# A change to a kernel

A Trainium2 kernel in raw Bass. Each change is traced through the code before it is run; then its result is given, and at the end why.

## The inputs

From the reference program:

~~~python
D_MODEL = 1024
BATCH = 1
SEQ = 512
DEPTH = 2
DEC_BATCH = 8
DEC_SEQ = 8
PAST_LEN = 4096
PAGE_SIZE = 128
N_A_LAYERS = DEPTH // 2
N_B_LAYERS = DEPTH - N_A_LAYERS
D_RNN = D_MODEL
RG_BLOCKS = 8
RG_BLOCK_W = D_RNN // RG_BLOCKS
CONV_W = 4
RG_C = 8.0
HEAD_DIM = 64
N_HEADS = D_MODEL // HEAD_DIM
N_KV_HEADS = 4
GROUP = N_HEADS // N_KV_HEADS
WINDOW = 128
ROPE_THETA = 10000.0
N_KEYS = 128
N_EXPERTS = N_KEYS * N_KEYS
PEER_HEADS = 8
PEER_TOPK = 16
D_KEY = 256
PEER_CHUNK = 128
EPS = 1e-6
kernel_name = 'yoco_rglru_swa_sink_peer_step'
_drawn_inputs = setup_inputs
def setup_inputs(seed: int = 0) -> dict:
    key = jax.random.key(seed)
    ks = jax.random.split(key, 32)
    f32 = jnp.float32
    def nrm(k, shape, scale):
        return jax.random.normal(k, shape, f32) * scale
    def gain(k, shape):
        return 1.0 + 0.02 * jax.random.normal(k, shape, f32)
    na, nb = N_A_LAYERS, N_B_LAYERS
    a0 = jax.random.uniform(ks[10], (na, D_RNN), f32, 0.9, 0.999)
    return {
        'x_prompt': nrm(ks[0], (BATCH, SEQ, D_MODEL), 1.0),
        'x_sample': nrm(ks[1], (DEC_BATCH, DEC_SEQ, D_MODEL), 1.0),
        'state_conv': nrm(ks[2], (na, DEC_BATCH, CONV_W - 1, D_RNN), 1.0),
        'state_h': nrm(ks[3], (na, DEC_BATCH, D_RNN), 0.5),
        'cache_k': nrm(ks[4], (DEC_BATCH, WINDOW, N_KV_HEADS, HEAD_DIM), 1.0),
        'cache_v': nrm(ks[5], (DEC_BATCH, WINDOW, N_KV_HEADS, HEAD_DIM), 1.0),
        'rg_norm': gain(ks[6], (na, D_MODEL)),
        'rg_w_in': nrm(ks[7], (na, D_MODEL, 2 * D_RNN), D_MODEL ** -0.5),
        'rg_conv_w': nrm(ks[8], (na, CONV_W, D_RNN), CONV_W ** -0.5),
        'rg_conv_b': nrm(ks[9], (na, D_RNN), 0.02),
        'rg_wa': nrm(ks[11], (na, RG_BLOCKS, RG_BLOCK_W, RG_BLOCK_W), RG_BLOCK_W ** -0.5),
        'rg_ba': nrm(ks[12], (na, D_RNN), 0.02),
        'rg_wx': nrm(ks[13], (na, RG_BLOCKS, RG_BLOCK_W, RG_BLOCK_W), RG_BLOCK_W ** -0.5),
        'rg_bx': nrm(ks[14], (na, D_RNN), 0.02),
        'rg_lambda': jnp.log(a0) - jnp.log1p(-a0),
        'rg_w_out': nrm(ks[15], (na, D_RNN, D_MODEL), D_RNN ** -0.5),
        'kv_norm': gain(ks[16], (D_MODEL,)),
        'w_kv': nrm(ks[17], (D_MODEL, 2 * N_KV_HEADS * HEAD_DIM), D_MODEL ** -0.5),
        'attn_norm': gain(ks[18], (nb, D_MODEL)),
        'w_q': nrm(ks[19], (nb, D_MODEL, N_HEADS * HEAD_DIM), D_MODEL ** -0.5),
        'sinks': nrm(ks[20], (nb, N_HEADS), 1.0),
        'w_o': nrm(ks[21], (nb, N_HEADS * HEAD_DIM, D_MODEL), (N_HEADS * HEAD_DIM) ** -0.5),
        'ffn_norm': gain(ks[22], (DEPTH, D_MODEL)),
        'peer_wq': nrm(ks[23], (DEPTH, D_MODEL, PEER_HEADS * D_KEY), D_MODEL ** -0.5),
        'peer_subkeys': nrm(ks[24], (DEPTH, 2, N_KEYS, D_KEY // 2), (D_KEY // 2) ** -0.5),
        'peer_u': nrm(ks[25], (DEPTH, N_EXPERTS, D_MODEL), D_MODEL ** -0.5),
        'peer_v': nrm(ks[26], (DEPTH, N_EXPERTS, D_MODEL), 0.1),
        'final_norm': gain(ks[27], (D_MODEL,)),
    }
def setup_inputs(seed=0):
    import zlib
    import numpy as np
    out = dict(_drawn_inputs(seed))
    spreads = {}
    factors = {'rg_ba': 8.0,
     'rg_bx': 7.859,
     'kv_norm': 2.856,
     'attn_norm': 8.0,
     'sinks': 12.006,
     'ffn_norm': 5.47,
     'final_norm': 9.624}
    for name, (base, spread) in spreads.items():
        noise = np.random.default_rng([zlib.crc32(name.encode()), seed]).standard_normal(out[name].shape)
        drawn = base * np.exp(spread * noise) if base else spread * noise
        out[name] = __import__('jax').numpy.asarray(drawn.astype(out[name].dtype))
    for name, factor in factors.items():
        out[name] = (out[name] * factor).astype(out[name].dtype)
    return out
~~~

## The kernel

This version passes the check below. Parts that the changes do not touch are left out, as marked.

~~~python
from contextlib import ExitStack
import concourse.bass as bass
from concourse import mybir
F32 = mybir.dt.float32
F32R = mybir.dt.float32r
U32 = mybir.dt.uint32
ALU = mybir.AluOpType
ACT = mybir.ActivationFunctionType
X = mybir.AxisListType.X
P = 128
D = 1024
NC = D // P
# ... lines 13 to 18 left out
GRP = NH // NKV
WIN = 128
NQB = TP // WIN
PH, TOPK = 8, 16
KEYS = 128
DN = 384
ND = DN // P
# ... lines 26 to 28 left out
SMP = NB * TS
S0 = SMP
S1 = P
ROWS = 8
# ... lines 33 to 38 stand in the diff
C_MP = C_SIN + T
C_MS = C_MP + 2 * WIN
C_N = C_MS + WIN + TS
(N_RG, N_F0, N_KV, N_AT, N_F1, N_FIN) = (NC * i for i in range(6))
# ... lines 43 to 48 left out
P_SINK = P_H0 + NC * NB
P_SKS = P_SINK + NH
P_SK = P_SKS + 1
# ... lines 52 to 56 left out
        return w + 1
    if w in (W_A, W_X):
        return D_A + NC * (w - W_A + 1)
    return w + 1 + 2 * (NC - 1)
# ... lines 61 to 69 stand in the diff
DOTS_UP = 193
def groups_of(m):
    lo = min(int(max(0, m - GROUP0) * GROUPS_PER_TILE), DN // 4)
# ... lines 73 to 91 stand in the diff
def after(name, l, n):
    return PER_LAYER[name] * l + n
class Chain:
    def __init__(self, eng, sem):
        self.eng, self.sem, self.n = eng, sem, 0
    def did(self, ins):
        ins.then_inc(self.sem, 1)
        self.n += 1
    def settle(self):
        self.eng.wait_ge(self.sem, self.n)
class Span:
    def __init__(self, nc, at, end):
        self.nc, self.at, self.end = nc, at, end
    def take(self, name, shape, dt=F32):
        size = 4
        for n in shape[1:]:
            size *= n
        t = self.nc.alloc_sbuf_tensor_at(name, shape, dt, offset=self.at, align_bytes=32)
        self.at += -(-size // 32) * 32
        assert self.at <= self.end, (name, self.at, self.end)
        return t
SB_LO, SB_HI = 16512, 229344
def decoder(nc, xin, consts, params, wts, wv, stconv, kcT, kc, vc, uT, u, v,
            yT, convP, hOut, kNew, vNewP, vNewS, kKeep, vKeep, convS, gate_dram, s_dram):
    with ExitStack() as ctx:
        sems = {}
        def sem(name):
            if name not in sems:
                sems[name] = ctx.enter_context(nc.semaphore(name))
            return sems[name]
        ps = ctx.enter_context(nc.psum_tensor("ps", [P, 8, 512], F32))
# ... lines 123 to 128 left out
        mark = base.take("mark", [P, 1])
        raw_at = base.at
# ... lines 131 to 133 left out
        x_at = base.at
# ... lines 135 to 142 left out
        st = Span(nc, x_at, xn_at)
        ig = st.take("ig", [P, NC, T])
        dec = st.take("dec", [P, NC, T])
        st = Span(nc, free_at, SB_HI)
# ... lines 147 to 154 left out
        st = Span(nc, x_at, xn_at)
# ... lines 156 to 158 left out
        st = Span(nc, free_at, SB_HI)
# ... lines 160 to 164 left out
        rot_at = st.at
        rot = st.take("rot", [P, 2, T])
        rc = st.take("rc", [P, 2, T])
        wv_at = st.at
        wv_sb = st.take("wv_sb", [P, NC, NKV * HD])
        st = Span(nc, rot_at, wv_at)
        pss = st.take("pss", [P, NB, WIN + TS])
        pssT = st.take("pssT", [P, NB, P])
        st = Span(nc, wv_at, SB_HI)
# ... lines 174 to 177 left out
        st = Span(nc, free_at, SB_HI)
        rowsB = st.take("rowsB", [P, ROWS // 2, D])
        phid = st.take("phid", [P, S0 + S1])
        pick = st.take("pick", [P, S0 + S1], U32)
        pgate = st.take("pgate", [P, S0 + S1])
        sring = st.take("sring", [P, 4, 2, DN])
        slotT = st.take("slotT", [P, 3, DN])
        slot = st.take("slot", [P, 2, 3, P])
        exs = st.take("exs", [P, 2, PH])
        top_at = st.at
        sv = st.take("sv", [P, 4, 2 * PH, TOPK])
        si = st.take("si", [P, 4, 2 * PH, TOPK], U32)
        svS = st.take("svS", [P, PH, TOPK])
        siS = st.take("siS", [P, PH, TOPK], U32)
# ... lines 192 to 198 stand in the diff
        gblk = st.take("gblk", [P, 2, KEYS, GB])
        st = Span(nc, top_at, gblk_at)
        hotA = st.take("hotA", [P, HOTS, KEYS])
# ... lines 202 to 211 stand in the diff
        more_at = st.at
        raw2 = st.take("raw2", [P, 4, NC, P])
        low2 = Span(nc, more_at, SB_HI).take("low2", [P, 4, NC, P], F32R)
        rowsA = Span(nc, xn_at, free_at).take("rowsA", [P, ROWS // 2, D])
        st = Span(nc, x_at, xn_at)
        ytok = st.take("ytok", [P, ND, D])
# ... lines 218 to 241 left out
        keyP = ps[:, IOTA, KEYS:KEYS + 2 * PH * TOPK]
        sbP = ps[:, IOTA, KEYS + 2 * PH * TOPK:]
        block = ctx.enter_context(nc.Block())
        @block.sync
        def _(spq):
# ... lines 247 to 249 left out
            def load_weights(lo, hi):
                for w in range(lo, hi):
                    if w - 2 in (W_A, W_X):
                        spq.wait_ge(sem("tile_done"), tiles_made(w - 2))
                    elif w >= 2:
# ... lines 255 to 334 left out
        def _(pool):
# ... lines 336 to 339 left out
            def split_weights(lo, hi):
                for w in range(lo, hi):
# ... lines 342 to 354 left out
                    if W_PQ0 <= w < W_K or w >= W_PQ1:
                        pool.wait_ge(sem("qh_ready"), w + 1 - (W_PQ0 if w < W_K else W_PQ1 - 2 * PH))
# ... lines 357 to 362 left out
                    pool.wait_ge(sem("wh_ready"), n + 1 - (2 * PH if w >= W_K else 0))
# ... lines 364 to 379 left out
            def experts(l):
                k = 0
                for m in range(KEYS):
                    pool.wait_ge(sem("hi_ready"), after("hi_ready", l, m + 1))
                    pool.tensor_tensor(low[:, m % 4], raw[:, m % 4], high[:, (m + 2) % 3].bitcast(F32),
                                       ALU.subtract).then_inc(sem("lo_ready"), 1)
# ... lines 386 to 396 left out
        def _(act):
# ... lines 398 to 410 left out
            def high_weight(l, f):
# ... lines 412 to 414 left out
                act.activation(high[:, w % 2], raw[:, w % 2], ACT.Copy).then_inc(sem("qh_ready"), 1)
            def split_x(k):
                for c in range(NC):
                    act.wait_ge(sem("x_whole"), k * NC + c + 1)
                    act.activation(xh[:, c], xn[:, c], ACT.Copy).then_inc(sem("xh_ready"), 1)
            def rg_lru():
# ... lines 421 to 432 left out
                for f in range(NC):
# ... lines 434 to 436 left out
                    act.activation(xpre[:, f, CW - 1:CW - 1 + H2], ps[:, b, 0:H2], ACT.Copy)
                    act.activation(xpre[:, f, CW - 1 + H2:CW - 1 + TP], ps[:, b + 1, 0:TP - H2], ACT.Copy
                                   ).then_inc(sem("pre_copied"), 1)
                    act.activation(xpreS[:, f, :, CW - 1:],
                                   ps[:, b + 1, TP - H2:H2].rearrange("p (b s) -> p b s", b=NB),
                                   ACT.Copy).then_inc(sem("d_free"), 1)
                for k, (d0, dst, bias) in enumerate(((D_A, rg, P_BA), (D_X, ig, P_BX))):
# ... lines 444 to 458 left out
                    act.activation(rg[:, f], rg[:, f], ACT.Sqrt, scale=-1.0).then_inc(sem("mult_ready"), 1)
                split_x(X_OUT)
            def queries(l):
# ... lines 462 to 471 stand in the diff
                        high_weight(l, f + 2)
                    else:
                        high_tile(l, f + 2 - 2 * PH)
                    if f >= 6:
                        act.wait_ge(sem("sc_done"), after("sc_done", l, f - 5))
                        act.wait_ge(sem("ss_done"), after("ss_done", l, (f - 6) // 4 + 1))
                    act.activation(two(qT[:, f % 6]), halves(dbank(d0 + f)), ACT.Copy).then_inc(sem("d_free"), 1)
# ... lines 479 to 481 left out
                copy_scores(2 * PH - 1)
            def high_tile(l, m):
# ... lines 484 to 489 left out
                elif m:
                    act.wait_ge(sem("tile_done"), (D_K, D_N)[l] - 2 + m)
                act.activation(high[:, (m + 2) % 3], tile_raw(m), ACT.Copy).then_inc(sem("hi_ready"), 1)
            def hidden(l):
# ... lines 494 to 497 left out
                def copy_slots(t):
                    act.wait_ge(sem("turned"), after("turned", l, t + 1))
                    act.activation(slotT[:, :, t * P:(t + 1) * P],
                                   ps[:, TURN, 0:3 * P].rearrange("p (a t) -> p a t", a=3),
                                   ACT.Copy).then_inc(sem("slot_ready"), 1)
                def weigh_ones(g):
                    act.wait_ge(sem("ones_made"), after("ones_made", l, g + 1))
                    for i in range(4):
                        n, k = 4 * g + i, (4 * g + i) % HOTS
                        ins = act.activation(hotB[:, k], hotB[:, k], ACT.Copy, scale=slotT[:, 2, n:n + 1])
                    ins.then_inc(sem("hot"), 1)
                def copy_gates(g):
# ... lines 510 to 513 left out
                    act.activation(gblk[:, b % 2, :, g * 4 % GB:g * 4 % GB + 4],
                                   ps[:, 2 + g % 2, :].rearrange("p (t k) -> p k t", t=4),
                                   ACT.Copy).then_inc(sem("g_copied"), 1)
# ... lines 517 to 521 left out
                for m in range(KEYS):
# ... lines 523 to 528 left out
                    for g in groups_of(m + 1):
                        weigh_ones(g)
                    for g in groups_of(m):
                        copy_gates(g)
# ... lines 533 to 543 stand in the diff
                    if m == PHID0_AT:
                        act.wait_ge(sem("row_used"), after("row_used", l, S0))
                        act.activation(phid[:, 0:S0], phid[:, 0:S0], ACT.Gelu).then_inc(sem("phid_ready"), 1)
                    high_tile(l, m + 3)
# ... lines 548 to 551 left out
            def output(l):
                def high_hidden(n):
# ... lines 554 to 556 left out
                    act.activation(hh[:, n % 3], sring[:, n // 2 % 4, n % 2], ACT.Copy
# ... lines 558 to 560 left out
                for n in range(KEYS):
# ... lines 562 to 565 left out
                    if n == PHID1_AT:
                        act.wait_ge(sem("row_used"), after("row_used", l, S0 + S1))
                        act.activation(phid[:, S0:], phid[:, S0:], ACT.Gelu).then_inc(sem("phid_ready"), 1)
                act.wait_ge(sem("mm_done"), after("mm_done", l, 2 * KEYS))
                for c in (0, 2):
                    act.activation(ytok[:, c], wide(YC[c]), ACT.Copy).then_inc(sem("y_copied"), 1)
            def rope_shift(first_tile, n):
                for f in range(n):
# ... lines 574 to 577 left out
                    for q in range(4):
                        src = 32 * (q ^ 1)
                        ins = act.activation(two(rot[32 * q:32 * q + 32, d % 2]),
                                             ps[src:src + 32, dbank(d):dbank(d) + 2, 0:H2], ACT.Copy)
                    ins.then_inc(sem("rot_ready"), 1)
            def attention():
# ... lines 584 to 601 left out
                for u in range(NQB * NKV):
# ... lines 603 to 605 left out
                    act.activation(prT[:, u % 2].rearrange("p (b j) k -> p b (j k)", b=2), ps[:, 2:4, :],
                                   ACT.Copy).then_inc(sem("prT_ready"), 1)
# ... lines 608 to 614 left out
                act.activation(pssN[:, :, :].rearrange("p (b j) k -> p b (j k)", b=2), ps[0:TS, 6:8, :],
                               ACT.Copy).then_inc(sem("pssT_ready"), 1)
# ... lines 617 to 630 left out
        def _(dve):
# ... lines 632 to 662 left out
            def rg_lru():
# ... lines 664 to 667 left out
                dve.tensor_scalar(sp[:, 1], sp[:, 0], 1.0, None, ALU.add).then_inc(sem("softplus_step"), 1)
# ... lines 669 to 701 left out
                for f in range(NC):
                    dve.wait_ge(sem("d_free"), D_X + f + 1)
                    chain.did(dve.tensor_tensor(ig[:, f], ig[:, f], xc[:, f], ALU.mult))
                for f in range(NC):
                    dve.wait_ge(sem("dec_ready"), f + 1)
                    chain.did(dve.tensor_tensor(xn[:, f], dec[:, f], dec[:, f], ALU.mult))
# ... lines 708 to 710 left out
                chain.did(dve.tensor_tensor(ah0[:, :, :], starts,
                                            prm[:, P_H0:P_H0 + NC * NB].rearrange("p (c b) -> p c b", c=NC),
                                            ALU.mult))
                chain.settle()
                chain.did(dve.memset(starts, 0.0))
                for f in range(NC):
                    dve.wait_ge(sem("tanh_ready"), f + 1)
                    dve.scalar_tensor_tensor(rg[:, f], xn[:, f], 1.0, rg[:, f], ALU.add, ALU.mult
                                             ).then_inc(sem("m2_ready"), 1)
                lag = 4
                for f in range(NC + lag):
                    if f < NC:
                        dve.wait_ge(sem("mult_ready"), f + 1)
                        chain.did(dve.tensor_tensor(ig[:, f], ig[:, f], rg[:, f], ALU.mult))
                    if f >= lag:
                        low_half(X_OUT, f - lag)
                    if f < NC:
                        chain.settle()
                        chain.did(dve.tensor_tensor(bstarts[:, f], bstarts[:, f], ah0[:, f], ALU.add))
                        chain.settle()
                        dve.tensor_tensor_scan(rg[:, f], dec[:, f], ig[:, f], 0.0, ALU.mult, ALU.add
# ... lines 732 to 735 left out
                                rg[:, :, TP:T].rearrange("p c (b s) -> p c b s", b=NB)[:, :, :, TS - 1]
                                ).then_inc(sem("hlast_ready"), 1)
                add_residual(D_OUT)
                dve.wait_ge(sem("d_free"), D_PQ0)
# ... lines 740 to 763 stand in the diff
                best, at = svS[:, 2 * q:2 * q + 2], siS[:, 2 * q:2 * q + 2]
                dve.wait_ge(sem("ss_done"), after("ss_done", l, q + 1))
                for a in range(2):
                    chain.did(dve.max(best[:, a, 0:8], scores(a)))
                chain.settle()
                for a in range(2):
                    chain.did(dve.max_index(at[:, a, 0:8], best[:, a, 0:8], scores(a)))
                    chain.did(dve.match_replace(scS2[:, a], best[:, a, 0:8], scores(a), BIG))
                chain.settle()
                dve.memset(mark[:, :], 0.0).then_inc(sem("scS_read"), 1)
                for a in range(2):
                    chain.did(dve.max(best[:, a, 8:16], scS2[:, a]))
                chain.settle()
                for a in range(2):
                    chain.did(dve.max_index(at[:, a, 8:16], best[:, a, 8:16], scS2[:, a]))
                chain.settle()
            def experts(l):
                rows_done = 0
                def dots(n):
                    nonlocal rows_done
                    for k in range(rows_done, min(rows_done + n, GATH)):
                        c = k % (S0 + S1)
                        row = row_slot(k)
                        if k == S0 + S1:
                            dve.wait_ge(sem("phid_ready"), after("phid_ready", l, 1))
                            chain.did(dve.tensor_tensor(phid[:, 0:S0], phid[:, 0:S0], pgate[:, 0:S0], ALU.mult))
                            chain.settle()
                        if k == S0 + S1 + S0:
                            dve.wait_ge(sem("phid_ready"), after("phid_ready", l, 2))
                            chain.did(dve.tensor_tensor(phid[:, S0:], phid[:, S0:], pgate[:, S0:], ALU.mult))
                            dve.wait_ge(sem("row_used"), after("row_used", l, k))
                            chain.did(dve.tensor_copy(accS0[:, :], wide(ACC)))
                            chain.settle()
                        dve.wait_ge(sem(f"row_loaded{k % ROWS}"), 16 * (GATH // ROWS * l + k // ROWS + 1))
                        if k < S0 + S1:
                            if k == 0:
                                dve.wait_ge(sem("xs_done"), after("xs_done", l, 1))
                            dve.scalar_tensor_tensor(row, row, 1.0, wide(XS0 if k < S0 else XS1), ALU.mult, ALU.mult,
                                                     accum_out=phid[:, c:c + 1]).then_inc(sem("row_used"), 1)
                        elif c in (0, S0):
                            dve.tensor_scalar(wide(ACC), row, phid[:, c:c + 1], None, ALU.mult
                                              ).then_inc(sem("row_used"), 1)
                        else:
                            dve.wait_ge(sem("row_used"), after("row_used", l, k))
                            dve.scalar_tensor_tensor(wide(ACC), row, phid[:, c:c + 1], wide(ACC), ALU.mult, ALU.add
                                                     ).then_inc(sem("row_used"), 1)
                    rows_done = min(rows_done + max(n, 0), GATH)
# ... lines 811 to 826 stand in the diff
                        if g and h % 4 == 3:
                            dots(1)
                    chain.settle()
                    for h in range(nh):
                        chain.did(dve.max_index(ci[:, h, 0:8], cv[:, h, 0:8], c[:, h]))
                        chain.did(dve.match_replace(c2[:, h], cv[:, h, 0:8], c[:, h], BIG))
                        if g and h % 2:
                            dots(1)
                    chain.settle()
                    for h in range(nh):
                        chain.did(dve.max(cv[:, h, 8:16], c2[:, h]))
                        if g and h % 4 == 3:
                            dots(1)
# ... lines 840 to 844 left out
                    dve.tensor_tensor(ex, cv[:, 0:nh], cv[:, 0:nh, 0:1].broadcast_to([P, nh, TOPK]),
                                      ALU.subtract).then_inc(sem("ex_in"), 1)
                    for h in range(nh):
                        chain.did(dve.max_index(ci[:, h, 8:16], cv[:, h, 8:16], c2[:, h]))
# ... lines 849 to 862 stand in the diff
                            iotaP[:, 0:TOPK].unsqueeze(1).unsqueeze(1).broadcast_to([P, nh, TOPK, TOPK]),
                            ALU.is_equal))
                        dots(g)
                    chain.settle()
                    for a in range(2):
                        chain.did(dve.tensor_tensor(
                            eq[a], eq[a], f4[:, :, a].unsqueeze(2).broadcast_to([P, nh, TOPK, TOPK]),
                            ALU.mult))
                        dots(g)
                    chain.settle()
                    for a in range(2):
                        chain.did(dve.tensor_reduce((ia, ib)[a], eq[a], X, ALU.add))
                        dots(g)
                    chain.settle()
                def take_rows(lo, ns, ia, ib):
                    chain.did(dve.tensor_scalar(ia, ia, float(KEYS), float(l * KEYS * KEYS), ALU.mult, ALU.add))
                    chain.settle()
                    dve.tensor_tensor(pick[:, lo:lo + ns], ia, ib, ALU.add).then_inc(sem("picked"), 1)
                def normalise(n, nh, ex):
                    dve.wait_ge(sem("ex_out"), after("ex_out", l, n))
                    chain.did(dve.tensor_reduce(exs[:, 0, 0:nh], ex, X, ALU.add))
                    chain.settle()
                    chain.did(dve.reciprocal(exs[:, 1, 0:nh], exs[:, 0, 0:nh]))
                    chain.settle()
                    return dve.tensor_tensor(ex, ex, exs[:, 1, 0:nh].unsqueeze(2).broadcast_to([P, nh, TOPK]),
                                             ALU.mult)
                def normalise_sparse():
                    chain.did(normalise(2, PH // 2, by_head(pgate[:, 0:S0])))
                    chain.did(normalise(2, PH, by_head(pgate[:, S0:])))
                def normalise_dense(t):
                    normalise(t + 3, PH, by_head(slot[:, t % 2, 2])).then_inc(sem("slots"), 1)
                def dense_pairs(t, between):
                    s = slot[:, t % 2]
                    dots(2)
                    best_pairs(sv[:, t], si[:, t], PH, 1, by_head(s[:, 2]), by_head(s[:, 0]), by_head(s[:, 1]),
                               ("turned", after("turned", l, t - 1)) if t >= 2 else None, between)
                def one_hots(t):
                    dve.wait_ge(sem("slot_ready"), after("slot_ready", l, t + 1))
                    for g in range(t * P // 4, (t + 1) * P // 4):
# ... lines 902 to 904 left out
                        for a, hot in enumerate((hotA, hotB)):
                            ins = dve.tensor_tensor(
                                hot[:, k:k + 4], iotaP.unsqueeze(1).broadcast_to([P, 4, KEYS]),
                                slotT[:, a, 4 * g:4 * g + 4].unsqueeze(2).broadcast_to([P, 4, KEYS]), ALU.is_equal)
                        ins.then_inc(sem("ones_made"), 1)
                        dots(min(2 if g % 5 < 2 else 1, S0 + S1 - rows_done))
                        if g == 8:
                            normalise_dense(2)
                def gate_hidden(n):
# ... lines 914 to 916 left out
                    dve.tensor_tensor(hb, hb, gt[:, n // GE % 2, :, n % GE * GB:(n % GE + 1) * GB], ALU.mult
                                      ).then_inc(sem("h_mul"), 1)
                def low_hidden(n):
                    dve.wait_ge(sem("hh_ready"), after("hh_ready", l, n + 1))
                    dve.tensor_tensor(hl[:, n % 3], sring[:, n // 2 % 4, n % 2], hh[:, n % 3].bitcast(F32),
                                      ALU.subtract).then_inc(sem("h_split"), 1)
                if l == 0:
                    dve.wait_ge(sem("consts_loaded"), 16)
                def low_tile(m):
# ... lines 926 to 954 stand in the diff
                    one_hots(t)
                dots(DOTS_UP - 3 - rows_done)
                for n in range(3):
# ... lines 958 to 961 left out
                dots(DOTS_UP - rows_done)
                for n in range(KEYS):
                    if n + 3 < KEYS:
                        gate_hidden(n + 3)
                    dots(1)
# ... lines 967 to 969 left out
                    dots(n % 2)
                dots(GATH)
# ... lines 972 to 975 left out
                for k in range(NC):
                    dve.wait_ge(sem("y_turned"), after("y_turned", l, k + 1))
                    dve.tensor_tensor(xT[:, k, 0:TP], xT[:, k, 0:TP], ps[:, (2, 3, 0, 1)[k % 4], :], ALU.add
                                      ).then_inc(sem("y_added"), 1)
                dve.wait_ge(sem("fold_done"), l + 1)
                dve.tensor_tensor(xT[:, :, TP:T], xT[:, :, TP:T], ps[:, ACC, :].rearrange("p (c t) -> p c t", c=NC),
                                  ALU.add).then_inc(sem("y_added"), 1)
                dve.wait_ge(sem("y_added"), after("y_added", l, NC + 1))
                dve.memset(mark[:, :], 0.0).then_inc(sem("x_ready"), 1)
            def rope(d0, n, dst):
                for f in range(n):
# ... lines 987 to 989 left out
                    chain.did(dve.tensor_tensor(rot[:, r], rot[:, r], atc[:, C_SIN - C_COS:C_SIN - C_COS + T], ALU.mult))
                    dve.tensor_tensor(two(rc[:, r]), halves(dbank(d)), two(atc[:, 0:T]), ALU.mult
# ... lines 992 to 994 left out
                    chain.did(dve.tensor_tensor(dst[:, 2 * f], rc[0:HD, r], rot[0:HD, r], ALU.add))
                    ins = dve.tensor_tensor(dst[:, 2 * f + 1], rc[HD:P, r], rot[HD:P, r], ALU.add)
                    ins.then_inc(sem("roped"), 1)
            def attention():
# ... lines 999 to 1005 left out
                dve.memset(mark[:, :], 0.0).then_inc(sem("k_ready"), 2)
# ... lines 1007 to 1014 left out
                def scale_max(u):
# ... lines 1016 to 1031 left out
                    sk = prm[:, P_SINK + kv * GRP:P_SINK + (kv + 1) * GRP]
# ... lines 1033 to 1038 left out
                def normalise(u):
# ... lines 1040 to 1045 left out
                    dve.tensor_tensor(p, p, m[:, 5, 0:GRP].unsqueeze(2).broadcast_to([P, GRP, 2 * WIN]),
                                      ALU.mult).then_inc(sem("p_ready"), 1)
# ... lines 1048 to 1108 left out
                dve.memset(mark[:, :], 0.0).then_inc(sem("x_whole"), NC)
# ... lines 1110 to 1113 left out
                dve.memset(mark[:, :], 0.0).then_inc(sem("x_ready"), 1)
# ... lines 1115 to 1124 left out
        def _(pe):
# ... lines 1126 to 1134 left out
            def project_tile(w0, d0, f, k):
# ... lines 1136 to 1139 left out
                for c in range(NC):
                    if f == 0:
                        pe.wait_ge(sem("xl_ready"), k * NC + c + 1)
                    for j, (a, x) in enumerate(((high[:, i], xh), (high[:, i], xl), (low[:, 2 + i], xh))):
# ... lines 1144 to 1161 left out
            def experts(l):
                w0, d0 = (W_PQ0, W_PQ1)[l], (D_PQ0, D_PQ1)[l]
                def scores(j):
                    pe.wait_ge(sem("d_free"), d0 + j + 1)
# ... lines 1166 to 1173 stand in the diff
                    if q:
                        pe.wait_ge(sem("scS_read"), after("scS_read", l, q))
                    for j in range(4 * q, 4 * q + 4):
                        e, a = j // 2 % 2, j % 2
                        sk = prm[:, P_SK + (2 * l + a) * KEYS:P_SK + (2 * l + a + 1) * KEYS]
                        ins = pe.matmul(ps[e * SMP:(e + 1) * SMP, SCS, a * KEYS:(a + 1) * KEYS],
                                        qT[:, j % 6, TP:T], sk, start=True, stop=True)
                    ins.then_inc(sem("ss_done"), 1)
                def up(m):
# ... lines 1183 to 1186 left out
                    for c in range(NC):
                        for k, (w, x) in enumerate(((a, xh), (a, xl), (b, xh))):
# ... lines 1189 to 1191 left out
                def sparse_x():
# ... lines 1193 to 1196 left out
                    pe.wait_ge(sem("sc_copied"), after("sc_copied", l, 2 * PH))
# ... lines 1198 to 1201 left out
                def turn(t):
                    pe.wait_ge(sem("slots"), after("slots", l, t + 1))
                    if t:
                        pe.wait_ge(sem("slot_ready"), after("slot_ready", l, t))
                    for a in range(3):
                        ins = pe.transpose(ps[:, TURN, a * P:(a + 1) * P], slot[:, t % 2, a], ident)
                    ins.then_inc(sem("turned"), 1)
                def gates(g):
# ... lines 1210 to 1212 left out
                    else:
                        pe.wait_ge(sem("row_used"), after("row_used", l, S0))
# ... lines 1215 to 1219 left out
                def down(n):
# ... lines 1221 to 1225 left out
                    for c in (0, 2, 1):
                        if n == 0:
# ... lines 1228 to 1231 left out
                            else:
                                pe.wait_ge(sem("row_used"), after("row_used", l, S0 + S1))
# ... lines 1234 to 1413 left out
        np.broadcast_to(sinks, (P, NH)), np.repeat(sinks, TS).reshape(P, 1), subkeys], axis=1)
# ... lines 1415 to 1455 left out
~~~

## The check

Each version is built for the chip and then run in the instruction-level simulator with its race detector on. The run must end, and the outputs must be finite and agree with the reference within bounds. A version can fail by a data race, a semaphore race, a deadlock, NaN or inf, wrong values, a read of memory that it has not written, or a refusal by the build. The simulator fills memory that was never written with NaN and refuses most reads of bytes that still belong to an earlier tile.

## Change 1, to the kernel above

~~~diff
--- before.py
+++ after.py
@@ -33,6 +33,8 @@
 GATH = 2 * (S0 + S1)
 EPS = 1e-6
 BIG = -3.0e38
+PAIR_ROWS = ((0, 1, 16), (1, 3, 8), (4, 4, 4), (8, 8, 1))
+PAIRS = sum(n * w for _, n, w in PAIR_ROWS)
 C_ID, C_IOTA, C_FOLD = 0, P, 2 * P
 C_COS = C_FOLD + SMP
 C_SIN = C_COS + T
@@ -61,9 +63,11 @@
 def splits_made(w):
     return w + 1 if w < W_A else w - 1
 (X_IN, X_OUT, X_F0, X_KV, X_AT, X_O, X_F1) = range(7)
-EXP_S, EXP_T = 8, (14, 26, 39)
-TURN_T = (28, 41, 52)
-GROUP0, GROUPS_PER_TILE = 45, 1.25
+EXP_S, EXP_T = 12, (22, 34, 54)
+TURN_T = (32, 52, 66)
+GROUP0, GROUPS_PER_TILE = 53, 1.4
+SCR = 4
+EARLY, LATE = (0, 1, 3), 2
 HOTS = 24
 GE = 8
 PHID0_AT, PHID1_AT = 64, 4
@@ -73,19 +77,19 @@
     hi = min(int(max(0, m + 1 - GROUP0) * GROUPS_PER_TILE), DN // 4)
     return range(lo, hi)
 def gathers_by(m):
-    if m < 4:
+    if m < 7:
         n = 0
-    elif m < 6:
-        n = 4 * (m - 3)
+    elif m < 9:
+        n = 4 * (m - 6)
     elif m < GROUP0:
-        n = 8 + 1.55 * (m - 5)
+        n = 8 + 1.4 * (m - 8)
     else:
-        n = 70 + 1.7 * (m - GROUP0)
+        n = 71 + 1.72 * (m - GROUP0)
     return min(int(n), DOTS_UP + 3)
 PER_LAYER = {
     "mm_done": 2 * KEYS, "hi_ready": 2 * KEYS, "lo_ready": KEYS, "vlo_ready": KEYS, "g_up": KEYS, "h_mul": KEYS, "h_split": KEYS,
     "hh_ready": KEYS, "row_used": GATH, "picked": 2, "xs_done": 1, "sc_done": 2 * PH, "sc_copied": 2 * PH,
-    "sc_read": 2 * PH, "scS_read": PH // 2, "ss_done": PH // 2, "ex_in": PH + PH // 2 + ND, "ex_out": 2 + ND, "turned": ND, "slot_ready": ND, "slots": ND,
+    "sc_read": 2 * PH, "scS_read": PH // 2, "ss_done": PH // 2, "ex_in": 3 + ND, "ex_out": 2 + ND, "turned": ND, "slot_ready": ND, "slots": ND,
     "hot": DN // 4, "ones_made": DN // 4, "iota_ready": 1, "g_done": DN // 4, "g_copied": DN // 4, "g_stored": 16 * NGB // 2, "gt_loaded": 16 * KEYS // GE // 2,
     "phid_ready": 2, "y_copied": 3, "a_copied": 1, "y_turned": NC, "y_added": NC + 1,
 }
@@ -192,7 +196,7 @@
         cv = st.take("cv", [P, PH, TOPK])
         ci = st.take("ci", [P, PH, TOPK], U32)
         cab = st.take("cab", [P, 2, PH, TOPK], U32)
-        cabf = st.take("cabf", [P, 2, PH, TOPK])
+        cabf = st.take("cabf", [P, 5, PH, TOPK])
         cand = st.take("cand", [P, PH, TOPK * TOPK])
         cand2 = st.take("cand2", [P, PH, TOPK * TOPK])
         gblk_at = st.at
@@ -202,10 +206,11 @@
         hotB = st.take("hotB", [P, HOTS, KEYS])
         gt = Span(nc, top_at, gblk_at).take("gt", [P, 2, NGB, GE * GB])
         st = Span(nc, gblk_at, SB_HI)
-        sc = st.take("sc", [P, 6, 4, KEYS])
+        sc = st.take("sc", [P, SCR, 3, KEYS])
         sc2 = st.take("sc2", [P, 4, KEYS])
         scS2 = st.take("scS2", [P, 2, KEYS])
         qT = st.take("qT", [P, 6, T])
+        scL = st.take("scL", [P, 2 * PH, KEYS])
         st = Span(nc, gblk_at, SB_HI)
         hh = st.take("hh", [P, 3, DN], F32R)
         hl = st.take("hl", [P, 3, DN], F32R)
@@ -462,10 +467,11 @@
                 d0 = (D_PQ0, D_PQ1)[l]
                 def copy_scores(j):
                     act.wait_ge(sem("sc_done"), after("sc_done", l, j + 1))
-                    if j >= 6:
-                        act.wait_ge(sem("sc_read"), after("sc_read", l, j - 5))
-                    act.activation(sc[:, j % 6].rearrange("p t k -> p (t k)"), ps[:, 4 + j % 2, :], ACT.Copy
-                                   ).then_inc(sem("sc_copied"), 1)
+                    if j >= SCR:
+                        act.wait_ge(sem("sc_read"), after("sc_read", l, j - SCR + 1))
+                    n = len(EARLY) * KEYS
+                    act.activation(sc[:, j % SCR].rearrange("p t k -> p (t k)"), ps[:, 4 + j % 2, 0:n], ACT.Copy)
+                    act.activation(scL[:, j], ps[:, 4 + j % 2, n:], ACT.Copy).then_inc(sem("sc_copied"), 1)
                 for f in range(2 * PH):
                     act.wait_ge(sem("tile_done"), d0 + f + 1)
                     if f + 2 < 2 * PH:
@@ -533,11 +539,11 @@
                     if m % 2:
                         store_pair(p)
                     if m == EXP_S:
-                        act.wait_ge(sem("ex_in"), after("ex_in", l, PH + PH // 2))
+                        act.wait_ge(sem("ex_in"), after("ex_in", l, 3))
                         act.activation(pgate[:, :], pgate[:, :], ACT.Exp).then_inc(sem("ex_out"), 2)
                     if m in EXP_T:
                         t = EXP_T.index(m)
-                        act.wait_ge(sem("ex_in"), after("ex_in", l, PH + PH // 2 + t + 1))
+                        act.wait_ge(sem("ex_in"), after("ex_in", l, 3 + t + 1))
                         act.activation(slot[:, t % 2, 2], slot[:, t % 2, 2], ACT.Exp).then_inc(sem("ex_out"), 1)
                     if m in TURN_T:
                         copy_slots(TURN_T.index(m))
@@ -740,24 +746,36 @@
                 dve.wait_ge(sem("states_out"), 48)
                 dve.memset(mark[:, :], 0.0).then_inc(sem("x_ready"), 1)
             def stage1(l, j):
-                b = sc[:, j % 6]
+                b = sc[:, j % SCR]
                 dve.wait_ge(sem("sc_copied"), after("sc_copied", l, j + 1))
-                for t in range(4):
-                    chain.did(dve.max(sv[:, t, j, 0:8], b[:, t]))
-                chain.settle()
-                for t in range(4):
-                    chain.did(dve.max_index(si[:, t, j, 0:8], sv[:, t, j, 0:8], b[:, t]))
-                    chain.did(dve.match_replace(sc2[:, t], sv[:, t, j, 0:8], b[:, t], BIG))
-                chain.settle()
-                for t in range(4):
-                    ins = dve.max(sv[:, t, j, 8:16], sc2[:, t])
-                    if t < 3:
-                        chain.did(ins)
-                ins.then_inc(sem("sc_read"), 1)
-                chain.settle()
-                dve.wait_ge(sem("sc_read"), after("sc_read", l, j + 1))
-                for t in range(4):
-                    chain.did(dve.max_index(si[:, t, j, 8:16], sv[:, t, j, 8:16], sc2[:, t]))
+                for i, t in enumerate(EARLY):
+                    chain.did(dve.max(sv[:, t, j, 0:8], b[:, i]))
+                chain.settle()
+                for i, t in enumerate(EARLY):
+                    chain.did(dve.max_index(si[:, t, j, 0:8], sv[:, t, j, 0:8], b[:, i]))
+                    chain.did(dve.match_replace(sc2[:, i], sv[:, t, j, 0:8], b[:, i], BIG))
+                chain.settle()
+                dve.memset(mark[:, :], 0.0).then_inc(sem("sc_read"), 1)
+                for i, t in enumerate(EARLY):
+                    chain.did(dve.max(sv[:, t, j, 8:16], sc2[:, i]))
+                chain.settle()
+                for i, t in enumerate(EARLY):
+                    chain.did(dve.max_index(si[:, t, j, 8:16], sv[:, t, j, 8:16], sc2[:, i]))
+            def stage1_late(js):
+                chain.settle()
+                for j in js:
+                    chain.did(dve.max(sv[:, LATE, j, 0:8], scL[:, j]))
+                chain.settle()
+                for i, j in enumerate(js):
+                    chain.did(dve.max_index(si[:, LATE, j, 0:8], sv[:, LATE, j, 0:8], scL[:, j]))
+                    chain.did(dve.match_replace(sc2[:, i], sv[:, LATE, j, 0:8], scL[:, j], BIG))
+                chain.settle()
+                for i, j in enumerate(js):
+                    chain.did(dve.max(sv[:, LATE, j, 8:16], sc2[:, i]))
+                chain.settle()
+                for i, j in enumerate(js):
+                    chain.did(dve.max_index(si[:, LATE, j, 8:16], sv[:, LATE, j, 8:16], sc2[:, i]))
+                chain.settle()
             def stage1_samples(l, q):
                 def scores(a):
                     return ps[:, SCS, a * KEYS:(a + 1) * KEYS]
@@ -811,16 +829,19 @@
                 def by_head(ap):
                     return ap.rearrange("p (h k) -> p h k", k=TOPK)
                 def best_pairs(svt, sit, nh, g, ex, ia, ib, free=None, between=None):
-                    c, c2 = cand[:, 0:nh], cand2[:, 0:nh]
+                    c, c2 = cand[:, 0:nh, 0:PAIRS], cand2[:, 0:nh, 0:PAIRS]
                     s4 = svt.rearrange("p (h a) k -> p h a k", a=2)
                     sif, sb = keyP[:, 0:2 * nh * TOPK], by_head(sbP[:, 0:nh * TOPK])
                     chain.did(dve.tensor_copy(sb, s4[:, :, 1]))
                     chain.did(dve.tensor_copy(by_head(sif), sit))
                     chain.settle()
-                    chain.did(dve.tensor_tensor(
-                        c.rearrange("p h (i j) -> p h i j", i=TOPK),
-                        s4[:, :, 0].unsqueeze(3).broadcast_to([P, nh, TOPK, TOPK]),
-                        sb.unsqueeze(2).broadcast_to([P, nh, TOPK, TOPK]), ALU.add))
+                    at = 0
+                    for i, n, w in PAIR_ROWS:
+                        chain.did(dve.tensor_tensor(
+                            c[:, :, at:at + n * w].rearrange("p h (i j) -> p h i j", j=w),
+                            s4[:, :, 0, i:i + n].unsqueeze(3).broadcast_to([P, nh, n, w]),
+                            sb[:, :, 0:w].unsqueeze(2).broadcast_to([P, nh, n, w]), ALU.add))
+                        at += n * w
                     chain.settle()
                     for h in range(nh):
                         chain.did(dve.max(cv[:, h, 0:8], c[:, h]))
@@ -849,14 +870,33 @@
                         if g and h % 2:
                             dots(1)
                     chain.settle()
-                    chain.did(dve.tensor_scalar(cab[:, 0, 0:nh], ci[:, 0:nh], 4, None, ALU.logical_shift_right))
-                    chain.did(dve.tensor_scalar(cab[:, 1, 0:nh], ci[:, 0:nh], TOPK - 1, None, ALU.bitwise_and))
-                    chain.settle()
-                    for a in range(2):
-                        chain.did(dve.tensor_copy(cabf[:, a, 0:nh], cab[:, a, 0:nh]))
+                    i_, j_, q_, t_, t2_ = (cabf[:, a, 0:nh] for a in range(5))
+                    chain.did(dve.tensor_scalar(cab[:, 0, 0:nh], ci[:, 0:nh], 3, None, ALU.logical_shift_right))
+                    chain.did(dve.tensor_scalar(cab[:, 1, 0:nh], ci[:, 0:nh], 2, None, ALU.logical_shift_right))
+                    chain.did(dve.tensor_copy(q_, ci[:, 0:nh]))
+                    chain.settle()
+                    chain.did(dve.tensor_copy(i_, cab[:, 0, 0:nh]))
+                    chain.did(dve.tensor_copy(j_, cab[:, 1, 0:nh]))
+                    chain.settle()
+                    dots(g)
+                    chain.did(dve.tensor_scalar(i_, i_, -1.0, 0.0, ALU.add, ALU.max))
+                    chain.settle()
+                    chain.did(dve.scalar_tensor_tensor(i_, j_, -6.0, i_, ALU.add, ALU.max))
+                    chain.settle()
+                    chain.did(dve.scalar_tensor_tensor(i_, q_, -48.0, i_, ALU.add, ALU.max))
+                    chain.settle()
+                    chain.did(dve.tensor_scalar(t_, i_, 8.0, 8.0, ALU.mult, ALU.add))
+                    chain.did(dve.tensor_scalar(t2_, i_, 4.0, 24.0, ALU.mult, ALU.add))
+                    chain.settle()
+                    chain.did(dve.scalar_tensor_tensor(t_, i_, 16.0, t_, ALU.mult, ALU.min))
+                    chain.did(dve.scalar_tensor_tensor(t2_, i_, 48.0, t2_, ALU.add, ALU.min))
+                    chain.settle()
+                    chain.did(dve.tensor_tensor(t_, t_, t2_, ALU.min))
+                    chain.settle()
+                    chain.did(dve.tensor_tensor(j_, q_, t_, ALU.subtract))
                     chain.settle()
                     f4 = sif.rearrange("p (h a k) -> p h a k", a=2, k=TOPK)
-                    eq = [b_.rearrange("p h (k i) -> p h k i", k=TOPK) for b_ in (c, c2)]
+                    eq = [b_[:, 0:nh].rearrange("p h (k i) -> p h k i", k=TOPK) for b_ in (cand, cand2)]
                     for a in range(2):
                         chain.did(dve.tensor_tensor(
                             eq[a], cabf[:, a, 0:nh].unsqueeze(3).broadcast_to([P, nh, TOPK, TOPK]),
@@ -926,29 +966,31 @@
                     dve.wait_ge(sem("hi_ready"), after("hi_ready", l, m + 1))
                     dve.tensor_tensor(tile_low(m), tile_raw(m), high[:, (m + 2) % 3].bitcast(F32), ALU.subtract
                                       ).then_inc(sem("vlo_ready"), 1)
-                def sample_pairs(q):
-                    stage1_samples(l, q)
-                    cols = slice(q * TOPK, (q + 1) * TOPK)
-                    best_pairs(svS[:, 2 * q:2 * q + 2], siS[:, 2 * q:2 * q + 2], 1, 0, by_head(pgate[:, cols]),
-                               by_head(slot[:, 0, 0, cols]), by_head(slot[:, 0, 1, cols]))
-                def last_tile_pairs(h):
-                    cols = slice(h * TOPK, (h + 1) * TOPK)
-                    best_pairs(sv[:, 3, 2 * h:2 * h + 2], si[:, 3, 2 * h:2 * h + 2], 1, 0,
-                               by_head(pgate[:, S0 + h * TOPK:S0 + (h + 1) * TOPK]),
+                def sample_pairs():
+                    best_pairs(svS[:, :, :], siS[:, :, :], PH // 2, 0, by_head(pgate[:, 0:S0]),
+                               by_head(slot[:, 0, 0, 0:S0]), by_head(slot[:, 0, 1, 0:S0]))
+                def last_tile_pairs(e):
+                    cols = slice(e * S1 // 2, (e + 1) * S1 // 2)
+                    best_pairs(sv[:, 3, e * PH:(e + 1) * PH], si[:, 3, e * PH:(e + 1) * PH], PH // 2, 0,
+                               by_head(pgate[:, S0 + e * S1 // 2:S0 + (e + 1) * S1 // 2]),
                                by_head(slot[:, 1, 0, cols]), by_head(slot[:, 1, 1, cols]))
                 dve.wait_ge(sem("iota_ready"), after("iota_ready", l, 1))
                 for j in range(2 * PH):
                     stage1(l, j)
-                    if j % 2:
-                        chain.settle()
-                        last_tile_pairs(j // 2)
                     if j % 4 == 0 and j:
-                        sample_pairs(j // 4 - 1)
-                sample_pairs(PH // 2 - 1)
+                        stage1_samples(l, j // 4 - 1)
+                    if j == PH:
+                        last_tile_pairs(0)
+                stage1_samples(l, PH // 2 - 1)
+                sample_pairs()
                 take_rows(0, S0, slot[:, 0, 0, 0:S0], slot[:, 0, 1, 0:S0])
+                last_tile_pairs(1)
                 take_rows(S0, S1, slot[:, 1, 0], slot[:, 1, 1])
                 dense_pairs(0, normalise_sparse)
                 dense_pairs(1, lambda: normalise_dense(0))
+                for q in range(4):
+                    stage1_late(range(4 * q, 4 * q + 4))
+                    dots(2)
                 dense_pairs(2, lambda: normalise_dense(1))
                 dots(S0 - rows_done)
                 for t in range(ND):
@@ -1166,8 +1208,8 @@
                     if j >= 2:
                         pe.wait_ge(sem("sc_copied"), after("sc_copied", l, j - 1))
                     sk = prm[:, P_SK + (2 * l + j % 2) * KEYS:P_SK + (2 * l + j % 2 + 1) * KEYS]
-                    for t in range(4):
-                        ins = pe.matmul(ps[:, 4 + j % 2, t * KEYS:(t + 1) * KEYS], qT[:, j % 6, t * P:(t + 1) * P], sk,
+                    for i, t in enumerate((*EARLY, LATE)):
+                        ins = pe.matmul(ps[:, 4 + j % 2, i * KEYS:(i + 1) * KEYS], qT[:, j % 6, t * P:(t + 1) * P], sk,
                                         start=True, stop=True)
                     ins.then_inc(sem("sc_done"), 1)
                 def sample_scores(q):
~~~

### Trace

**Step 1. Hunks in order.**
- Constants: PAIR_ROWS and PAIRS.
- Schedule: EXP_S 12, EXP_T (22,34,54), TURN_T (32,52,66), GROUP0 53, GROUPS_PER_TILE 1.4, SCR 4, EARLY, LATE.
- `gathers_by`: new slopes and offsets. `ex_in` per layer becomes 3 + ND.
- SBUF: `cabf` 2 to 5 planes, `sc` to [P,4,3,KEYS], new `scL` [P,16,KEYS].
- ACT: `copy_scores` in two copies from banks 4 and 5; new `ex_in` thresholds.
- DVE: `stage1` on three tiles, new `stage1_late`, 64-wide candidates, new index decode, samples in one batch, last tile in two.
- PE: score columns in the order 0, 1, 3, 2.

**Step 2. Candidate set.** Rows are i=0 with 16 (positions 0..15), i=1..3 with 8 (16..39), i=4..7 with 4 (40..55), i=8..15 with 1 (56..63), so PAIRS = 64. A top-16 pair needs (i+1)(j+1) ≤ 16, so i=1 needs j≤7, i=4 needs j≤2, i=7 needs j≤1, i=8 needs j=0. All are included, and flattened order is kept for ties.

**Step 3. Does the decode invert it?** i is the largest of (q>>3)-1, 0, (q>>2)-6 and q-48.
- q=15: 0. q=16: 1. q=39: max(3,3) = 3. q=40: 4.
- q=51: max(5,6,3) = 6. q=55: 7. q=56: max(6,8,8) = 8. q=63: 15.

The base is min(16i, 8i+8, 4i+24, i+48): 0, 16, 24, 32, 40, 44, 48, 52, 56, 57 up to 63. These are the row starts, and `j_` = q - base. Each dependent pair has a `chain.settle()` between. `j_`'s old value is read before it is overwritten, behind several settles. The values are right.

**Step 4. Operand legality.** The `ALU.add` takes SBUF `s4` and PSUM `sb`, one PSUM input, which the Trainium skill on PSUM allows for VectorE. Patterns have three free dimensions, as before. `eq` uses the full 256 columns of `cand`, written whole before the reduce.

**Step 5. Scores.** PE puts tiles 0, 1, 3 in columns 0..383 and tile 2 in 384..511. ACT copies `0:n` with n=384 to `sc`, and `n:` to `scL[:, j]`. The increment is on the second copy; ACT's queue is strict FIFO. The `sc` slot is j%4: j=4 waits `sc_read` for 1, j=15 for 12. The `mark` memset that raises `sc_read` follows `chain.settle()` after the last read of `b`. In `stage1_late`, js 0..3, 4..7, 8..11, then 12..15, use four `sc2` slots, settled at both ends. `scL[:, j]` is ordered by `sc_copied`. This part holds.

**Step 6. Batches.** `last_tile_pairs(0)` runs at j=8, reading sv columns 0..7. Stage1(7)'s trailing `max_index` is settled inside stage1(8). `last_tile_pairs(1)` reads 8..15, settled by `stage1_samples(3)`. pgate ranges 64..127 and 128..191 are covered, and the samples cover 0..63. `ex_in` is raised once each by samples, last 0, last 1, then dense 0, 1, 2: six, matching 3 + ND.

**Step 7. Exp and turn order.** `normalise_sparse` needs `ex_out` 2, given at m=12, where ACT waits `ex_in` 3, raised earlier. Dense 1's `between` needs `ex_out` 3, given at m=22 on `ex_in` 4. Dense 2's needs 4 at m=34 on 5. Turn 0 at 32 precedes the `turned` wait of dense 2. `normalise_dense(2)` at g==8 needs 5 at m=54. No cycle appears from these alone.

**Step 8. Space.** `sc` falls from 12288 to 6144 bytes, `scL` adds 8192, `cabf` adds 1536. The total cannot be formed since several lines are left out. These three sizes together grow by 3584 bytes.

**Step 9. Rows consumed before the one-hots.** Each dense `best_pairs` with g=1 calls: `dots(2)` first, 2 for h%4==3, 4 for h%2, 2, 4 for the second `max_index` loop, the new `dots(g)` 1, and 6 in the eq stages. That is 21, so 63 for three. The new `dots(2)` four times add 8, giving 71; `dots(S0 - rows_done)` then adds nothing. The old count was 20 each, 60, then 64. Rows in lines 840 to 844, if any, would only raise this.

**Step 10. Can the gathers keep up?** In `one_hots`, each group does 2 dots when g%5<2, else 1: 7 per five groups, capped at S0+S1 = 192. At 1.4 groups per tile this is 1.96 rows per tile, while `gathers_by` grows by 1.72. Before, the demand was 1.75 against 1.7.

ACT at tile m runs `for g in groups_of(m + 1): weigh_ones(g)`, which waits `ones_made` g+1. DVE produces that only after the dots of groups 0..g-1, each waiting `row_loaded`. Until ACT passes, it does not reach `high_tile(l, m + 3)`. So `hi_ready` stands at m+3, and Pool, which waits `hi_ready` m'+1, reaches at most m'=m+2. The gather lines of Pool are left out; that iteration m' issues up to `gathers_by(m')` is read from the name.
- m=52: g=0 needs 71 rows; `gathers_by(54)` = 72. Passes.
- m=54: groups up to 3, 71+5 = 76; `gathers_by(56)` = int(76.16) = 76. Just passes.
- m=55: group 4, 71+6 = 77; `gathers_by(57)` = int(77.88) = 77.
- m=56: groups 5 and 6 (int(1.4·5)=7). Group 6 needs 71+9 = 80; `gathers_by(58)` = int(79.6) = 79. Row 79 has not been gathered.

**Step 11. Does an unseen offset rescue it?** Take m=114: groups up to int(88.2)-1 = 87, past g=86, whose preceding dots are 17·7+2 = 121, so all 192 rows are needed. `gathers_by(116)` = int(71+108.36) = 179. The gap is 13 rows, over seven tiles, and a one-tile offset in Pool's loop does not cover it. Even starting at 64 rows, m=117 needs 192 while `gathers_by(119)` = 184.

For the old numbers at m=117, demand 192 met `gathers_by(117)` = int(192.4) = 192. That schedule closed exactly with no run-ahead, which supports the reading of the pacing function.

**Step 12. The cycle.** DVE waits `row_loaded` for a row Pool has not issued. Pool waits `hi_ready` from ACT. ACT waits `ones_made` from DVE. All three are in program order, so no timing opens the loop.

**Step 13. Weighing.** The arithmetic, score ring and counts hold. The forecast is a hang in layer 0's hidden phase, around tile 56 or later depending on Pool's unseen lines. It does not depend on the schedule, and no earlier fault was found. The remaining doubt is Pool's left-out gather loop.

Verdict before the run: it deadlocks (chance of passing: 13 in 100).

### Result

The version deadlocked.

~~~text
DeadlockException: Deadlock detected!
simulate(): machine quiescent with 23 timeline(s) still parked — deadlock:
  core 0 I-12500: parked on SemWait { wait: SyncWait { sync_type: semaphore, id: 168, ant_name: Some("row_loaded7"), wait_mode: sem_ge_imm, wait_value: Some(160), wait_reg: None }, receive_overhead_ns: 7 }
  core 0 I-22049: parked on SemWait { wait: SyncWait { sync_type: semaphore, id: 189, ant_name: Some("hot"), wait_mode: sem_ge_imm, wait_value: Some(7), wait_reg: None }, receive_overhead_ns: 12 }
  core 0 I-2264: parked on SemWait { wait: SyncWait { sync_type: semaphore, id: 157, ant_name: Some("hi_ready"), wait_mode: sem_ge_imm, wait_value: Some(60), wait_reg: None }, receive_overhead_ns: 35 }
[cut]
~~~

## Trying a fix

Steps 10 and 12 found this fault. The wait for 160 on `row_loaded7` is row 79 of layer 0, one past `gathers_by(58)` = 79; `hi_ready` 60 is Pool's wait at m=59, and `hot` 7 is PE's for group 6. A repair must pace gathers at 1.4 · 1.4 = 1.96 rows per tile.

~~~diff
--- before.py
+++ after.py
@@ -85,5 +85,5 @@
         n = 8 + 1.4 * (m - 8)
     else:
-        n = 71 + 1.72 * (m - GROUP0)
+        n = 74 + 1.96 * (m - GROUP0)
     return min(int(n), DOTS_UP + 3)
 PER_LAYER = {
~~~

At m=56 group 6 needs 80 rows and `gathers_by(58)` becomes 83; at m=114 all 192 are needed and 196 are allowed. With the slopes equal, the margin no longer shrinks. The new risk is Pool running ahead and waiting for `row_used`: the 24 one-hot slots likely let DVE run six groups ahead, and eight row slots add to that, so a lead of about three rows fits. Later phases of the change are untested, and a second fault may lie there. Chance of passing: 77 in 100.

The patched version passed the check.

The run confirms that a larger start and slope end the hang; it was not run on a chip, and neither number was tested alone. The patch cures the fault, giving up only the change's start of 71 and slope of 1.72. "One past `gathers_by(58)` = 79" is off: the last row allowed is 78. "Must pace gathers at 1.96" is too strong: a larger offset allows a smaller slope. Reading `hot` 7 as group 6 rests on left-out lines.

## Why change 1 failed

The rule, from the code: at the furthest tile that Pool can reach, `gathers_by` has to allow every row that the DVE consumes before the one-hots that let ACT advance.

Before the change the start of 70 stood above the 64 rows already consumed. That margin carried the slope of 1.7 under a demand of 1.75 to the end of the one-hots.

The cycle lies in the program's own waits, so a chip would hang as well; not run.

The trace in hindsight. The forecast was right. Step 10 decided it, naming row 79 missing at tile 56 with groups 5 and 6.

Step 11 is false in one support: "That schedule closed exactly with no run-ahead". By step 10's own rule ACT at m = 117 lets Pool reach tile 119, where the old function gives int(70 + 1.7·74) = 195 against 192, three rows spare. The fault does not need this claim.

Steps 10 to 12 rested on Pool's left-out gather loop, read from the name `gathers_by`, and step 9 could not see what lines 840 to 844 add. The stall at row 79 fits both readings and settles step 13's "around tile 56 or later" at 56. The patched version's pass bears out the shortage.

To carry over. When a change alters the `dots` calls, the group schedule or `gathers_by`, recount the cumulative rows needed before each group against `gathers_by` at the furthest tile Pool can reach, for both the starting offset and the slope.
